# A change to a kernel

A Trainium2 kernel in raw Bass. Each change is traced through the code before it is run; then its result is given, and at the end why.

## The inputs

From the reference program:

~~~python
D_MODEL = 1024
BATCH = 1
SEQ = 512
DEPTH = 2
EPS = 1e-6
MLSTM_HEADS = 4
MLSTM_HEAD_DIM = 128
MLSTM_WIDTH = MLSTM_HEADS * MLSTM_HEAD_DIM
MLSTM_CHUNK = 128
CONV_GROUPS = 4
CONV_CH = D_MODEL // 2
CONV_K = 3
IN0_WIDTH = 4 * MLSTM_WIDTH + 2 * MLSTM_HEADS + 3 * CONV_CH
MIX0_WIDTH = MLSTM_WIDTH + CONV_CH
SB_HEADS = 16
SB_HEAD_DIM = D_MODEL // SB_HEADS
SB_BLOCK = 128
PEER_HEADS = 8
PEER_NKEYS = 128
PEER_EXPERTS = PEER_NKEYS * PEER_NKEYS
PEER_QDIM = 256
PEER_HALF = PEER_QDIM // 2
PEER_TOPK = 16
PEER_TOKEN_BLOCK = 128
kernel_name = "hybrid_mlstm_conv_stickbreak_peer"
_drawn_inputs = setup_inputs
def setup_inputs(seed: int = 0) -> dict:
    key = jax.random.key(seed)
    ks = iter(jax.random.split(key, 40))
    nrm = lambda shape, s: jax.random.normal(next(ks), shape, jnp.float32) * s
    gain = lambda n: 1.0 + 0.02 * jax.random.normal(next(ks), (n,), jnp.float32)
    D = D_MODEL
    inp = {}
    inp["x"] = nrm((BATCH, SEQ, D), 1.0)
    inp["c"] = nrm((BATCH, D), 1.0)
    inp["l0_ada_w"] = nrm((D, 6 * D), 0.2 * D ** -0.5)
    inp["l0_ada_b"] = nrm((6 * D,), 0.01)
    inp["l0_norm_mix"] = gain(D)
    inp["l0_w_in"] = nrm((D, IN0_WIDTH), D ** -0.5)
    inp["l0_b_igate"] = nrm((MLSTM_HEADS,), 0.5)
    inp["l0_b_fgate"] = jnp.linspace(3.0, 6.0, MLSTM_HEADS, dtype=jnp.float32) + nrm((MLSTM_HEADS,), 0.1)
    inp["l0_conv_w"] = nrm((CONV_K, CONV_CH), CONV_K ** -0.5)
    inp["l0_mlstm_norm"] = gain(MLSTM_WIDTH)
    inp["l0_w_out"] = nrm((MIX0_WIDTH, D), MIX0_WIDTH ** -0.5)
    inp["l0_norm_ffn"] = gain(D)
    inp["l0_peer_wq"] = nrm((D, PEER_HEADS * PEER_QDIM), D ** -0.5)
    inp["l0_peer_k1"] = nrm((PEER_NKEYS, PEER_HALF), PEER_HALF ** -0.5)
    inp["l0_peer_k2"] = nrm((PEER_NKEYS, PEER_HALF), PEER_HALF ** -0.5)
    inp["l0_peer_u"] = nrm((PEER_EXPERTS, D), D ** -0.5)
    inp["l0_peer_v"] = nrm((PEER_EXPERTS, D), PEER_HEADS ** -0.5)
    inp["l1_ada_w"] = nrm((D, 6 * D), 0.2 * D ** -0.5)
    inp["l1_ada_b"] = nrm((6 * D,), 0.01)
    inp["l1_norm_mix"] = gain(D)
    inp["l1_w_qkv"] = nrm((D, 3 * D), D ** -0.5)
    inp["l1_q_norm"] = gain(SB_HEAD_DIM)
    inp["l1_k_norm"] = gain(SB_HEAD_DIM)
    inp["l1_w_out"] = nrm((D, D), D ** -0.5)
    inp["l1_norm_ffn"] = gain(D)
    inp["l1_peer_wq"] = nrm((D, PEER_HEADS * PEER_QDIM), D ** -0.5)
    inp["l1_peer_k1"] = nrm((PEER_NKEYS, PEER_HALF), PEER_HALF ** -0.5)
    inp["l1_peer_k2"] = nrm((PEER_NKEYS, PEER_HALF), PEER_HALF ** -0.5)
    inp["l1_peer_u"] = nrm((PEER_EXPERTS, D), D ** -0.5)
    inp["l1_peer_v"] = nrm((PEER_EXPERTS, D), PEER_HEADS ** -0.5)
    return inp
def setup_inputs(seed=0):
    import zlib
    import numpy as np
    out = dict(_drawn_inputs(seed))
    spreads = {}
    factors = {'l0_b_igate': 43.312,
     'l0_mlstm_norm': 2.868,
     'l1_ada_b': 2.75,
     'l1_norm_mix': 3.281,
     'l1_q_norm': 6.577,
     'l1_k_norm': 6.454,
     'l1_norm_ffn': 10.156}
    for name, (base, spread) in spreads.items():
        noise = np.random.default_rng([zlib.crc32(name.encode()), seed]).standard_normal(out[name].shape)
        drawn = base * np.exp(spread * noise) if base else spread * noise
        out[name] = __import__('jax').numpy.asarray(drawn.astype(out[name].dtype))
    for name, factor in factors.items():
        out[name] = (out[name] * factor).astype(out[name].dtype)
    return out
~~~

## The kernel

This version passes the check below. Parts that the changes do not touch are left out, as marked.

~~~python
from contextlib import ExitStack
import concourse.bass as bass
from concourse import mybir
F32 = mybir.dt.float32
F32R = mybir.dt.float32r
BF16 = mybir.dt.bfloat16
U32 = mybir.dt.uint32
ALU = mybir.AluOpType
ACT = mybir.ActivationFunctionType
AX_X = mybir.AxisListType.X
ds = bass.ds
P = 128
SEQ = 512
D = 1024
DC = D // P
EPS = 1e-6
CH = SEQ // P
HEADS = 4
SB_HEADS = 16
HD = D // SB_HEADS
PH = 8
TOPK = 16
NKEYS = 128
V_AHEAD = 3
KEPT = 4
A_RING = 8
UNIT = 4
U_EARLY = 26
QUAD = 4
FETCHED = P
DENSE_T = SEQ - FETCHED
DENSE_C = DENSE_T // P
PICKS = PH * TOPK
U_ROWS, V_ROWS = 4, 4
QUADS = DENSE_T // QUAD
QUAD_FROM = U_EARLY * DC + 12
LOW_AHEAD = 2
BATCH = 48
PIECES = 4
NBATCH = DENSE_T // BATCH
BATCH_QUADS = BATCH // QUAD
def quad_step(q):
# ... lines 43 to 48 stand in the diff
    if n < ROWS_FROM:
        return range(0)
    return range(min(PICKS, 5 * (n - ROWS_FROM) // 4), min(PICKS, 5 * (n - ROWS_FROM + 1) // 4))
U_DOTS = max(rows_of(n).stop for n in range(U_EARLY, NKEYS))
Z_AT = PICKS - U_DOTS + 2
LOWEST = -3.0e38
PAIRS = ((0, 1, 16), (1, 3, 8), (3, 7, 4), (7, 15, 2), (15, 16, 1))
N_PAIRS = sum((end - first) * w for first, end, w in PAIRS)
PAIR_FROM = [sum((min(a, end) - min(a, first)) * w for first, end, w in PAIRS) for a in range(TOPK)]
MASKED = -1.0e30
HEADS_FROM = 13
ADA_FROM = 6
NO_SIGN = 0x7FFFFFFF
N_IN = 29
N_OUT = DC
N_WQ = 2 * PH
N_DENSE = 2 * NKEYS
N_QKV = 3 * DC
IN0 = 0
OUT0 = IN0 + N_IN
WQ0 = OUT0 + N_OUT
DENSE0 = WQ0 + N_WQ
QKV1 = DENSE0 + N_DENSE
OUT1 = QKV1 + N_QKV
WQ1 = OUT1 + N_OUT
DENSE1 = WQ1 + N_WQ
N_TILES = DENSE1 + N_DENSE
WQ = (WQ0, WQ1)
DENSE = (DENSE0, DENSE1)
OUTP = (OUT0, OUT1)
RING = 4
LEAD = 3
ADA = 6 * DC
def evacuators():
    dense = "a" * NKEYS + "n" * (NKEYS - DC) + "d" * DC
    layer = "d" * N_OUT + "a" * N_WQ + dense
    return "a" * N_IN + layer + "a" * N_QKV + layer
COUNTS = {"scores": N_WQ, "sc": N_WQ, "ranked": N_WQ, "gate_arg": 1, "gate_exp": 1, "ex": 3, "ex_tp": 3,
          "exT": 5, "hot": QUADS, "one": QUADS, "one_lo": QUADS, "gate_lo": 1, "g_mm": QUADS, "g_hi": QUADS, "g_out": QUADS, "stored0": 16 * PIECES * ((NBATCH + 1) // 2), "stored1": 16 * PIECES * (NBATCH // 2), "picked": 2,
          "h_rows": 1, "h_copied": 1, "v_row": 16 * PICKS // V_ROWS, "dotted": PICKS, "z_gel": 2,
          "added": PICKS, "acc": DENSE_C - 1, "y_rows": 2 * DENSE_C, "turned": DC,
          "gel_stored": 16 * (NKEYS // 4 - 1), "unit0": 16 * NKEYS // UNIT - 16, "unit1": 16 * NKEYS // UNIT, "product": NKEYS, "a_hi": NKEYS,
          "acted": NKEYS}
NORMS = ("n0", "f0", "n1", "f1")
NORM_COUNTS = {"sq": DC, "acc": DC, "sum": 1, "var": 1, "std": 1, "diag": 2, "rstd": 1, "y": DC, "hi": DC, "lo": DC}
SHIFT = {"n0": (0, 0), "f0": (0, 3 * DC), "n1": (1, 0), "f1": (1, 3 * DC)}
def counted(layer):
    return {name: n * layer for name, n in COUNTS.items()}
def normed(tag, name):
    return NORMS.index(tag) * NORM_COUNTS[name]
OUT_DOTS, V_DOTS, QKV_DOTS = 6, 18, 12
V_COL = OUT_DOTS
QKV_COL = V_COL + V_DOTS
OUT1_COL = QKV_COL + QKV_DOTS
N_ADA = 10 * DC
ADA_SPARE = 4
EVAC = evacuators()
assert len(EVAC) == N_TILES
def emptied(kind, t):
    return EVAC[:t + 1].count(kind)
def build(nc, stream, x_t, c, ada, ada_b, gains, gate_b, conv_w, mnorm, keys, qk_norm, u0, v0, u1, v1, out_t):
    ctx = ExitStack()
    base = -(-nc.sbuf_base // 64) * 64
    limit = nc.sbuf_usable_end
    place = [base]
    def sb(name, shape, dt=F32):
        size = mybir.dt.size(dt)
        for n in shape[1:]:
            size *= n
        t = nc.alloc_sbuf_tensor_at(name, shape, dt, offset=place[0])
        place[0] += -(-size // 64) * 64
        assert place[0] <= limit, (name, place[0], limit)
        return t
    ident = sb("ident", [P, P])
    identb = sb("identb", [P, P], BF16)
    ones = sb("ones", [P, P])
    mean = sb("mean", [P, 1])
    ones_r = sb("ones_r", [P, P], F32R)
    root_mean = sb("root_mean", [P, CH])
    halfones = sb("halfones", [P, P])
# ... lines 129 to 148 left out
    raw = sb("raw", [P, RING, D])
# ... lines 150 to 225 left out
    i16f = sb("i16f", [P, CH * PH, 2, TOPK])
    topv = sb("topv", [P, CH, PH, TOPK])
    topi = sb("topi", [P, CH, PH, TOPK], U32)
    ex = sb("ex", [P, 3, CH, PH, TOPK])
    red = sb("red", [P, CH, PH])
    ranked_end = place[0]
    place[0] = arena + N_WQ * SEQ * 4
    pos = sb("pos", [P, 2, CH * PH * TOPK], U32)
    fifteen = sb("fifteen", [P, CH * PH * TOPK], U32)
    i16d = sb("i16d", [P, CH * PH, 2, TOPK])
    place[0] = ranked_end
    assert place[0] <= limit - 4 * SEQ * 4
    place[0] = arena
    stage = sb("stage", [P, 2, NKEYS, BATCH])
    exT = sb("exT", [P, 2, DENSE_T])
    expert = sb("expert", [P, PICKS])
    gate_lo = sb("gate_lo", [P, DENSE_T])
    hot = sb("hot", [P, 2, 2, QUAD, NKEYS], F32R)
    gate_hi = hot[:, 0, 0].rearrange("p t e -> p (t e)")[:, 0:DENSE_T]
    place[0] = max(place[0], ranked_end)
    h_rows = sb("h_rows", [P, D])
    row_of = sb("row_of", [P, PICKS], U32)
    share = sb("share", [P, PICKS])
    z = sb("z", [P, PICKS])
    u_rows = sb("u_rows", [P, U_ROWS, D])
    assert place[0] <= limit - 4 * DENSE_T * 4 - (limit % 64)
    place[0] = arena
    y_rows = sb("y_rows", [P, DENSE_C, D])
    place[0] = hot_at
    plane = sb("plane", [P, 2, QUAD, 2, NKEYS], F32R)
    gel_at = limit - 4 * DENSE_T * 4 - (limit % 64)
    place[0] = gel_at
    gel = sb("gel", [P, 4, DENSE_T])
    place[0] = arena
    gates = sb("gates", [P, 2, NBATCH, UNIT, BATCH])
    gin = sb("gin", [P, 2, UNIT, DENSE_T])
    a_hi = sb("a_hi", [P, A_RING, DENSE_T], F32R)
    a_lo = sb("a_lo", [P, A_RING, DENSE_T], F32R)
    assert place[0] <= ranked_end
    place[0] = h_lo_at
    v_rows = sb("v_rows", [P, V_ROWS, D])
    place[0] = h_hi_at
    fetched = sb("fetched", [P, D])
    g_dram = [nc.dram_tensor(f"g_dram{l}", (NBATCH, P, NKEYS, BATCH), F32, kind="Internal").ap()
              for l in range(2)]
    gel_dram = [nc.dram_tensor(f"gel_dram{l}", (NKEYS, P, DENSE_T), F32, kind="Internal").ap() for l in range(2)]
    banks = ctx.enter_context(nc.psum_tensor("banks", [P, RING, SEQ], F32))
    bank = [banks[:, i, :] for i in range(RING)]
    gbank = [ctx.enter_context(nc.psum_tensor(f"gbank{i}", [P, QUAD, 2, NKEYS], F32)) for i in range(2)]
    misc = [gbank[i // 2][:, 2 * (i % 2):2 * (i % 2) + 2].rearrange("p t n e -> p (t n e)") for i in range(4)]
    keys_at = bank[2][:, 0:NKEYS]
    high_part = bank[2][:, NKEYS:]
    posf = gbank[1][:].rearrange("p (n t) m e -> p n (t m e)", n=2)
    sums = [[misc[2], misc[3]], [bank[2], bank[3]], [bank[0], bank[1]]]
    sems = {}
    def S(name):
        if name not in sems:
            sems[name] = ctx.enter_context(nc.semaphore(name))
        return sems[name]
    landed = [S(f"landed{i}") for i in range(RING)]
    split_hi, split_lo, tile_done = S("split_hi"), S("split_lo"), S("tile_done")
    emptied_sem = {"a": S("emptied_a"), "d": S("emptied_d")}
    def wait(eng, sem, value):
        if isinstance(value, int) and value <= 0:
            return
        eng.wait_ge(sem, value)
    def zq(h, j, n):
        b = (bank, misc)[h % 2][min(j, 2)]
        return b[:, 0:P] if j == 3 else b[:, n * P:]
    def obank(h):
        return (bank, misc)[h % 2][3]
    together = (1, 2, 4, 4)
    block = ctx.enter_context(nc.Block())
    @block.sync
    def _(sp_):
        def load(i, s):
            sp_.dma_start(raw[:, s, :], stream[ds(i * RING + s, 1), :, :].rearrange("a p n -> p (a n)")
                          ).then_inc(landed[s], 16)
        for k in range(DC):
            if k < RING:
# ... lines 306 to 319 stand in the diff
        def link(ins, n=[0]):
            n[0] += 1
            ins.then_inc(S("pool_link"), 1)
            pool.wait_ge(S("pool_link"), n[0])
        for dst, src in ((adab, ada_b), (gain, gains), (gateb, gate_b), (convw, conv_w), (mnormc, mnorm),
                         (keysT, keys), (qkn, qk_norm)):
            pool.dma_start(dst[:], src).then_inc(S("small_landed"), 16)
        for t, v in ((ident, 0.0), (identb, 0.0), (ones, 1.0), (mean, 1.0 / D), (halfones, 1.0), (negtri, -1.0),
                     (masked, MASKED), (causal, 1.0), (rowsel, 0.0)):
            last = pool.memset(t[:], v)
        link(last)
        for t in (ident, identb):
            pool.affine_select(out=t[:], in_=t[:], compare_op=ALU.not_equal, fill=1.0, base=0,
                               pattern=[[-1, P]], channel_multiplier=1)
        pool.affine_select(out=rowsel[:], in_=rowsel[:], compare_op=ALU.not_equal, fill=1.0, base=0,
                           pattern=[[-1, HEADS], [0, P]], channel_multiplier=1)
        for t in (negtri, masked):
            pool.affine_select(out=t[:], in_=t[:], compare_op=ALU.is_ge, fill=0.0, base=0,
                               pattern=[[-1, P]], channel_multiplier=1)
        pool.affine_select(out=causal[:], in_=causal[:], compare_op=ALU.is_ge, fill=0.0, base=0,
                           pattern=[[1, P]], channel_multiplier=-1)
        pool.affine_select(out=halfones[:, 0:HD], in_=halfones[:, 0:HD], compare_op=ALU.is_ge, fill=0.0,
                           base=HD - 1, pattern=[[0, HD]], channel_multiplier=-1)
        pool.affine_select(out=halfones[:, HD:], in_=halfones[:, HD:], compare_op=ALU.is_ge, fill=0.0,
                           base=-HD, pattern=[[0, HD]], channel_multiplier=1)
        pool.iota(iota[:], [[1, P]], base=0, channel_multiplier=0,
                  allow_small_or_imprecise_dtypes=True).then_inc(S("const_ready"), 1)
        def low(t, off=0):
            s = t % RING
            pool.wait_ge(split_hi, t + 1 + off)
            pool.tensor_tensor(w_lo[:, s, :], raw[:, s, :], w_hi[:, s, :].bitcast(F32),
                               ALU.subtract).then_inc(split_lo, 1)
        def lows(first, end):
            wait(pool, split_lo, first)
            rounds = (end - first) // RING
            with pool.Fori(0, rounds) as i:
                for t in range(first, first + RING):
                    low(t, i * RING)
            for t in range(first + rounds * RING, end):
                low(t)
        def u_fetch(layer, j):
            past = counted(layer)
            wait(pool, S("dotted"), past["dotted"] + j - U_ROWS + 1)
            pool.indirect_dma_start(u_rows[:, j % U_ROWS, :], None, (u0, u1)[layer],
                                    bass.IndirectOffsetOnAxis(ap=row_of[:, j:j + 1], axis=0)
                                    ).then_inc(S(f"u_row{layer}_{j % U_ROWS}"), 16)
        def v_fetch(layer, j):
            past = counted(layer)
            wait(pool, S("added"), past["added"] + j - V_ROWS + 1)
            pool.indirect_dma_start(v_rows[:, j % V_ROWS, :], None, (v0, v1)[layer],
                                    bass.IndirectOffsetOnAxis(ap=row_of[:, j:j + 1], axis=0)
                                    ).then_inc(S(f"v_row{j % V_ROWS}"), 16)
        def peer(layer):
            past = counted(layer)
            for n in range(U_EARLY, U_GATED):
                if n == U_EARLY:
                    pool.wait_ge(S("picked"), past["picked"] + 2)
                    for j in range(U_ROWS - 1):
                        u_fetch(layer, j)
                low(DENSE[layer] + n + LOW_AHEAD)
                for j in rows_of(n):
                    u_fetch(layer, j + U_ROWS - 1)
            for j in range(rows_of(U_GATED).start + U_ROWS - 1, min(PICKS, U_DOTS + U_ROWS - 1)):
                u_fetch(layer, j)
            pool.wait_ge(tile_done, DENSE[layer] + NKEYS)
            for j in range(PICKS):
                v_fetch(layer, j)
                if U_DOTS + U_ROWS - 1 + j < PICKS:
                    u_fetch(layer, U_DOTS + U_ROWS - 1 + j)
        lows(0, DENSE0 + U_EARLY + LOW_AHEAD)
        peer(0)
        lows(DENSE0 + 2 * NKEYS, DENSE1 + U_EARLY + LOW_AHEAD)
        peer(1)
    @block.scalar
    def _(act):
        def high(t, off=0):
            if t >= N_TILES:
                return
            s = t % RING
            act.wait_ge(landed[s], 16 * (t // RING + 1) + off * (16 // RING))
            wait(act, tile_done, t - RING + 1 + off)
            act.activation(w_hi[:, s, :], raw[:, s, :], ACT.Copy).then_inc(split_hi, 1)
# ... lines 402 to 412 left out
        def ada_load(n, off=0):
            wait(act, S("ada_used"), n - 1 + off)
            src = ada[ds(2 * DC + n + off, 1), :, :].rearrange("a p n -> p (a n)")
# ... lines 416 to 420 left out
        def spare_load(tile, col, first, i):
            if i >= ADA_SPARE:
                act.wait_ge(S("ada_used"), 4 * DC + col + i - ADA_SPARE + 1)
            b = (first + i) % ADA_SPARE
# ... lines 425 to 475 left out
        for m in range(N_IN):
# ... lines 477 to 485 left out
            which, k = divmod(m - 1, 4)
# ... lines 487 to 500 left out
            if HEADS_FROM <= m < N_IN - 1:
                head_work(*divmod(m - HEADS_FROM, 4))
# ... lines 503 to 520 left out
                    for i in range(ADA_SPARE):
                        spare_load(ada_out, (0, OUT1_COL)[layer], (0, OUT_DOTS + QKV_DOTS)[layer], i)
                elif layer == 0 and m == 4 or layer and m < 5:
                    for i in range(2):
                        spare_load(ada_out, (0, OUT1_COL)[layer], (0, OUT_DOTS + QKV_DOTS)[layer],
                                   ADA_SPARE + i + (2 * m - 2 if layer else 0))
        def peer(layer):
            past = counted(layer)
            norm(f"f{layer}")
            def scores_out(m):
                act.wait_ge(S("scores"), past["scores"] + m + 1)
                act.activation(sc[:, m, :, :], misc[m % 2][:].rearrange("p (c n) -> p c n", c=CH),
                               ACT.Copy).then_inc(S("sc"), 1)
            for m in range(N_WQ):
                t = WQ[layer] + m
                high(t + LEAD)
                act.wait_ge(tile_done, t + 1)
                wait(act, S("scores"), past["scores"] + m - 1)
                act.activation(qs[:, m % 2, :], bank[t % RING][:], ACT.Copy
                               ).then_inc(emptied_sem["a"], 1)
                if m:
                    scores_out(m - 1)
            scores_out(N_WQ - 1)
            t0 = DENSE[layer]
            stored = [S(f"gel_stored{s}") for s in range(4)]
            def u_tile(n, off=0, quads=()):
                t, s = t0 + n, n % 4
                high(t + LEAD, off)
                for q in quads:
                    gates_high(q)
                    if q + 2 < QUADS:
                        low_planes(q + 2)
                act.wait_ge(tile_done, t + 1 + off)
                wait(act, stored[s], past["gel_stored"] + 16 * (n // 4) + off * 4)
                act.activation(gel[:, s, :], bank[t % 2][:, 0:DENSE_T], ACT.Gelu).then_inc(emptied_sem["a"], 1)
                if n >= NKEYS - KEPT:
                    return
                act.wait_ge(emptied_sem["a"], emptied("a", t) + off)
                act.dma_start(gel_dram[layer][ds(n + off, 1)].rearrange("a p t -> p (a t)"), gel[:, s, :]
                              ).then_inc(stored[s], 16)
            for n in range(4):
                u_tile(n)
            act.wait_ge(S("h_rows"), past["h_rows"] + 1)
            for n in range(2):
                last = act.activation(h_rows[:, n * SEQ:(n + 1) * SEQ], misc[2 + n][:], ACT.Copy)
            last.then_inc(S("h_copied"), 1)
            first = 16
            with act.Fori(0, (first - 4) // 4) as i:
                for n in range(4, 8):
                    u_tile(n, i * 4)
            for n in range(first, first + 4):
                u_tile(n)
            act.wait_ge(S("gate_arg"), past["gate_arg"] + 1)
            act.activation(ex[:, 2, :, :], ex[:, 2, :, :], ACT.Exp).then_inc(S("gate_exp"), 1)
            for n in range(first + 4, U_EARLY):
                u_tile(n)
            act.wait_ge(S("ex_tp"), past["ex_tp"] + 3)
            for n in range(2):
                act.activation(exT[:, n, :], misc[n][:, 0:DENSE_T], ACT.Copy).then_inc(S("exT"), 1)
            act.activation(gate_hi, misc[2][:, 0:DENSE_T], ACT.Copy).then_inc(S("exT"), 1)
            act.activation(keys_at, iota[:], ACT.Copy).then_inc(S("exT"), 1)
            act.wait_ge(S("exT"), past["exT"] + 3)
            act.activation(high_part, gate_hi.bitcast(F32), ACT.Copy).then_inc(S("exT"), 1)
            def low_planes(q):
                if q == 0:
                    act.wait_ge(S("gate_lo"), past["gate_lo"] + 1)
                act.wait_ge(S("hot"), past["hot"] + q + 1)
                for u in range(QUAD):
                    last = act.activation(plane[:, q % 2, u, 1, :], hot[:, q % 2, 1, u, :].bitcast(F32), ACT.Copy,
                                          scale=gate_lo[:, QUAD * q + u:QUAD * q + u + 1])
                last.then_inc(S("one_lo"), 1)
            def gates_high(q):
                b, o = q // BATCH_QUADS, QUAD * (q % BATCH_QUADS)
                act.wait_ge(S("g_mm"), past["g_mm"] + q + 1)
                if b >= 2 and o == 0:
                    act.wait_ge(S(f"stored{b % 2}"), past[f"stored{b % 2}"] + 16 * PIECES * (b // 2))
                act.activation(stage[:, b % 2, :, o:o + QUAD], gbank[q % 2][:, :, 0].rearrange("p t e -> p e t"),
                               ACT.Copy).then_inc(S("g_hi"), 1)
            def store_piece(b, i):
                own = slice(i * NKEYS // PIECES, (i + 1) * NKEYS // PIECES)
# ... lines 601 to 616 stand in the diff
                act.activation(a_hi[:, n % A_RING, :], x, ACT.Copy).then_inc(S("a_hi"), 1)
            low_planes(0)
            low_planes(1)
            batch_at = {quad_step(BATCH_QUADS * b + BATCH_QUADS - 1) // DC + 1: b for b in range(NBATCH)}
            for n in range(U_EARLY, NKEYS):
                u_tile(n, quads=[q for q in range(QUADS) if quad_step(q) // DC == n])
                for i in range(PIECES):
                    if n - i in batch_at and (i == 0 or batch_at[n - i] < NBATCH - 1):
                        store_piece(batch_at[n - i], i)
# ... lines 626 to 638 stand in the diff
            for s in range(4):
                act.wait_ge(stored[s], past["gel_stored"] + 16 * (NKEYS // 4 - 1))
            def gelu_rows(n):
                own = slice(n * Z_HALF, Z_HALF if n == 0 else PICKS)
                act.wait_ge(S("dotted"), past["dotted"] + own.stop)
                act.activation(z[:, own], z[:, own], ACT.Gelu).then_inc(S("z_gel"), 1)
            for v in range(NKEYS):
                if v == 0:
                    gelu_rows(0)
                if v == Z_AT:
# ... lines 649 to 656 stand in the diff
                    v_ada_load(v // 7)
            def summed(c):
                if c < DENSE_C - 1:
                    act.wait_ge(S("acc"), past["acc"] + c + 1)
                else:
                    act.wait_ge(tile_done, t0 + 2 * NKEYS)
            for c in range(DENSE_C):
                summed(c)
                act.activation(y_rows[:, c, 0:SEQ], sums[c][0][:], ACT.Copy).then_inc(S("y_rows"), 1)
            if layer == 0:
                for k in range(DC):
                    square("n1", k, (emptied_sem["d"], emptied("d", t0 + 2 * NKEYS - DC + k)))
        projected_out(0)
        peer(0)
        norm("n1")
        def root(m):
            act.wait_ge(S("qk_var"), m + 1)
            act.activation(qrs[:], qrs[:], ACT.Sqrt).then_inc(S("qk_std"), 1)
        def v_out(k):
            act.wait_ge(S("av_tp"), k + 1)
            act.activation(av[:, :, k * P:(k + 1) * P], misc[k % 2][:].rearrange("p (c n) -> p c n", c=CH),
                           ACT.Copy).then_inc(S("av_out"), 1)
        for m in range(N_QKV):
            t = QKV1 + m
            high(t + LEAD)
            act.wait_ge(tile_done, t + 1)
            if m < 2 * DC:
                wait(act, S("qk_done"), m - 1)
                act.activation(qsq[:, m % 2, :], bank[t % RING][:], ACT.Square)
                act.activation(qf[:, m % 2, :], bank[t % RING][:], ACT.Copy
                               ).then_inc(emptied_sem["a"], 1)
            else:
                if m < 2 * DC + 2:
                    act.wait_ge(S("qk_done"), m - 1)
                wait(act, S("av_tp"), m - 2 * DC - 1)
                act.activation(qf[:, m % 2, :], bank[t % RING][:], ACT.Copy
                               ).then_inc(emptied_sem["a"], 1)
            if 1 <= m <= 2 * DC:
                root(m - 1)
            if m > 2 * DC:
                v_out(m - 2 * DC - 1)
            if 2 * DC - ADA_SPARE <= m < 2 * DC:
                spare_load(ada_mid, QKV_COL, OUT_DOTS, m - 2 * DC + ADA_SPARE)
            elif 2 * DC + 2 <= m < 2 * DC + 6:
                for i in range(2):
                    spare_load(ada_mid, QKV_COL, OUT_DOTS, ADA_SPARE + 2 * (m - 2 * DC - 2) + i)
        v_out(DC - 1)
        act.preload_act_table_set("natural_log_exp_and_others")
        act.activation(negtri_r[:], negtri[:], ACT.Copy)
        act.activation(negones_r[:], ones[:], ACT.Copy, scale=-1.0).then_inc(S("neg"), 1)
        def sticks(h):
            for j in range(CH):
                act.wait_ge(S("z_abs"), CH * h + j + 1)
                zs = sp[:, h % 2, j, j * P:]
                act.activation(zs, zs, ACT.Exp, scale=-1.0).then_inc(S("z_exp"), 1)
                act.wait_ge(S("z_exp"), CH * h + j + 1)
                act.activation(zs, zs, ACT.Ln, bias=1.0).then_inc(S("z_ln"), 1)
        def stick_highs(h):
            wait(act, S("logw"), CH * h)
            for j in range(CH):
                act.wait_ge(S("sp"), CH * h + j + 1)
                act.activation(sp_hi[:, j, j * P:], sp[:, h % 2, j, j * P:], ACT.Copy
                               ).then_inc(S("sp_hi"), 1)
        def weights(h):
            for j in range(CH):
                act.wait_ge(S("logw"), CH * h + together[j])
                wait(act, S("att_out"), h)
                act.activation(att[:, j, j * P:], zq(h, j, j), ACT.Exp).then_inc(S("att"), 1)
        def mixed(h):
            o = HD * (h % 2)
            act.wait_ge(S("att_out"), h + 1)
            act.activation(h_hi[o:o + HD, h // 2, :], obank(h)[o:o + HD, :], ACT.Copy
                           ).then_inc(S("o_hi"), 1)
        sticks(0)
        stick_highs(0)
        for h in range(SB_HEADS):
            if h + 1 < SB_HEADS:
                sticks(h + 1)
            if h:
                mixed(h - 1)
# ... lines 737 to 742 left out
        for m in range(DC):
            act.wait_ge(emptied_sem["d"], emptied("d", N_TILES - 1) - DC + m + 1)
            act.dma_start(out_t[:, m, :], xT[:, m, :]).then_inc(S("out_stored"), 16)
    @block.tensor
    def _(pe):
        def tile(t, hi, lo, off=0, ready=None, width=SEQ, more=None):
            b = bank[t % RING]
            pe.wait_ge(split_lo, t + 1 + off)
            if t >= RING:
                k = EVAC[t - RING]
                pe.wait_ge(emptied_sem[k], emptied(k, t - RING) + off)
# ... lines 754 to 767 left out
        def u_tile(t, off=0, ready=None):
            pe.wait_ge(split_lo, t + 1 + off)
            pe.wait_ge(emptied_sem["a"], emptied("a", t - 2) + off)
# ... lines 771 to 780 left out
        def v_tile(layer, v):
            t = DENSE[layer] + NKEYS + v
            past = counted(layer)
            pe.wait_ge(split_lo, t + 1)
            pe.wait_ge(S("acted"), past["acted"] + v + 1)
# ... lines 786 to 789 left out
            for c in range(DENSE_C):
                own = slice(c * P, (c + 1) * P)
                ah, al = a_hi[:, v % A_RING, own], a_lo[:, v % A_RING, own]
# ... lines 793 to 799 left out
        def turn_sums(layer):
            past = counted(layer)
            pe.wait_ge(S("added"), past["added"] + PICKS)
            pe.wait_ge(S("y_rows"), past["y_rows"] + 2 * DENSE_C)
            for k in range(DC):
                if k >= 4:
                    pe.wait_ge(emptied_sem["d"], emptied("d", DENSE[layer] + 2 * NKEYS - DC + k - 4))
                own = slice(k * P, (k + 1) * P)
                for c in range(CH):
                    rows = y_rows[:, c, own] if c < DENSE_C else fetched[:, own]
# ... lines 810 to 821 left out
        def begin(t):
            pe.wait_ge(split_lo, t + 1)
            if t >= RING:
                pe.wait_ge(emptied_sem[EVAC[t - RING]], emptied(EVAC[t - RING], t - RING))
        def highs(t, k, first):
            w = slice(k * P, (k + 1) * P)
            pe.matmul(bank[t % RING][:], w_hi[:, t % RING, w], h_hi[:, k, :], start=first, stop=False)
# ... lines 829 to 867 left out
        def head_work(h, step):
# ... lines 869 to 892 left out
            elif step == 2:
# ... lines 894 to 896 left out
                for b, vn, st, done in ((misc[1], lambda k: ones[:], P, "den"),
# ... lines 898 to 904 left out
                    last.then_inc(S(done), 1)
# ... lines 906 to 910 left out
        for m in range(N_IN):
# ... lines 912 to 936 left out
            if m >= HEADS_FROM:
                head_work(*divmod(m - HEADS_FROM, 4))
# ... lines 939 to 951 left out
        def peer(layer):
            past = counted(layer)
# ... lines 954 to 969 left out
            t0 = DENSE[layer]
# ... lines 971 to 980 left out
            with pe.Fori(0, (U_EARLY - 4) // 4) as i:
                for n in range(4, 8):
                    u_tile(t0 + n, off=i * 4)
# ... lines 984 to 1084 left out
    def _(dve):
# ... lines 1086 to 1090 left out
        def ada_dot(n, dst, off=0):
            s = n % 2
            dve.wait_ge(S(f"ada{s}"), 16 * (n // 2 + 1) + (off * 8))
# ... lines 1094 to 1103 left out
        def biased(first, end):
            return dve.tensor_tensor(mod[:, 1, first:end], mod[:, 1, first:end], adab[:, 1, first:end], ALU.add)
# ... lines 1106 to 1139 left out
        def x_update(t, m, n, off=0, width=SEQ):
            dve.wait_ge(tile_done, t + 1 + off)
            if emptied("d", t) > DC:
                dve.wait_ge(emptied_sem["d"], emptied("d", t) - DC + off)
# ... lines 1144 to 1294 left out
        for m in range(11, N_IN):
# ... lines 1296 to 1300 left out
            if m >= HEADS_FROM:
                head_work(*divmod(m - HEADS_FROM, 4))
# ... lines 1303 to 1328 left out
        def peer(layer):
            past = counted(layer)
# ... lines 1331 to 1354 left out
            def choose(h):
                at = 0
                for first, end, w in PAIRS:
                    n = end - first
                    last = dve.tensor_tensor(
                        cand[:, :, at:at + n * w].rearrange("p c (a b) -> p c a b", a=n),
                        v16[:, :, h, 0, first:end].unsqueeze(3).to_broadcast([P, CH, n, w]),
# ... lines 1362 to 1411 left out
            def low(t, off=0):
                s = t % RING
                dve.wait_ge(split_hi, t + 1 + off)
                dve.tensor_tensor(w_lo[:, s, :], raw[:, s, :], w_hi[:, s, :].bitcast(F32),
                                  ALU.subtract).then_inc(split_lo, 1)
            def one_hots(q):
                tok = slice(QUAD * q, QUAD * q + QUAD)
                full = [P, 2, QUAD, NKEYS]
                if q >= 2:
                    dve.wait_ge(S("g_mm"), past["g_mm"] + q - 1)
                dve.tensor_tensor(hot[:, q % 2], keys_at.unsqueeze(1).unsqueeze(1).to_broadcast(full),
                                  exT[:, 0:2, tok].unsqueeze(3).to_broadcast(full),
# ... lines 1424 to 1442 left out
            def add_row(j):
                if j in (0, Z_HALF):
                    own = slice(j, PICKS if j else Z_HALF)
                    dve.wait_ge(S("z_gel"), past["z_gel"] + (2 if j else 1))
                    link(dve.tensor_tensor(share[:, own], share[:, own], z[:, own], ALU.mult))
# ... lines 1448 to 1456 left out
            def product(n, off=0):
                u, j = n // UNIT, n % UNIT
                if j == 0:
                    dve.wait_ge(S(f"unit{u % 2}"), past[f"unit{u % 2}"] + 32 * (u // 2 + 1) - (0 if u % 2 else 16))
                x = gin[:, u % 2, j, :]
                if n < KEPT:
                    dve.wait_ge(emptied_sem["a"], emptied("a", DENSE[layer] + NKEYS - KEPT + n))
                    x = gel[:, n % 4, :]
                dve.tensor_tensor(x.rearrange("p (b t) -> p b t", b=NBATCH),
                                  x.rearrange("p (b t) -> p b t", b=NBATCH),
                                  gates[:, u % 2, :, j, :], ALU.mult).then_inc(S("product"), 1)
            def a_low(n, off=0):
                hi, lo = a_hi[:, n % A_RING, :], a_lo[:, n % A_RING, :]
                dve.wait_ge(S("a_hi"), past["a_hi"] + n + 1 + off)
                x = gel[:, n % 4, :] if n < KEPT else gin[:, n // UNIT % 2, n % UNIT, :]
                dve.tensor_tensor(lo, x, hi.bitcast(F32), ALU.subtract
                                  ).then_inc(S("acted"), 1)
            q = 0
            for n in range(U_EARLY, NKEYS):
                if n == U_GATED:
                    dve.wait_ge(split_lo, DENSE[layer] + U_GATED + LOW_AHEAD)
                if n >= U_GATED:
                    low(DENSE[layer] + n + LOW_AHEAD)
# ... lines 1480 to 1489 left out
            for v in range(NKEYS):
                if v + LOW_AHEAD < NKEYS:
                    low(DENSE[layer] + NKEYS + v + LOW_AHEAD)
# ... lines 1493 to 1501 left out
            def summed(c):
                if c < DENSE_C - 1:
                    dve.wait_ge(S("acc"), past["acc"] + c + 1)
                else:
                    dve.wait_ge(tile_done, DENSE[layer] + 2 * NKEYS)
# ... lines 1507 to 1509 left out
            for k in range(DC):
                t = DENSE[layer] + 2 * NKEYS - DC + k
# ... lines 1512 to 1525 left out
        for m in range(2 * DC):
# ... lines 1527 to 1531 left out
            which, k = divmod(m, DC)
# ... lines 1533 to 1576 left out
def kernel(**inputs):
# ... lines 1578 to 1583 left out
    def expert_tiles(u, v):
        ut = u.reshape(P, NKEYS, DC, P).transpose(1, 3, 2, 0).reshape(NKEYS, P, D)
        vt = np.roll(v.reshape(P, NKEYS, D).transpose(1, 0, 2), KEPT, 0)
# ... lines 1587 to 1594 left out
    stream = np.concatenate(
# ... lines 1596 to 1599 left out
    data = {
        "stream": stream,
# ... lines 1602 to 1620 left out
~~~

## The check

Each version is built for the chip and then run in the instruction-level simulator with its race detector on. The run must end, and the outputs must be finite and agree with the reference within bounds. A version can fail by a data race, a semaphore race, a deadlock, NaN or inf, wrong values, a read of memory that it has not written, or a refusal by the build. The simulator fills memory that was never written with NaN and refuses most reads of bytes that still belong to an earlier tile.

## Change 1, to the kernel above

~~~diff
--- before.py
+++ after.py
@@ -43,6 +43,7 @@
     return QUAD_FROM + 15 * q // 2
 U_GATED = quad_step(QUADS - 1) // DC + 1
 FIRST_UNIT_AT = U_GATED + 4
+UNIT_LEAD = 6
 ROWS_FROM = U_EARLY + 1
 Z_HALF = 96
 def rows_of(n):
@@ -306,14 +307,46 @@
                 load(0, k)
             sp_.dma_start(ada_first[:, k, :, :], ada[0:2 * DC].rearrange("(s k) p n -> k p s n", s=2)[k]
                           ).then_inc(S(f"ada_first{k}"), 16)
-        full = N_TILES // RING
-        with sp_.Fori(1, full) as i:
-            for s in range(RING):
-                sp_.wait_ge(split_lo, i * RING + s - RING + 1)
-                load(i, s)
-        for t in range(full * RING, N_TILES):
-            sp_.wait_ge(split_lo, t - RING + 1)
-            load(full, t - full * RING)
+        def load_after(t, off=0):
+            sp_.wait_ge(split_lo, t - RING + 1 + off)
+            sp_.dma_start(raw[:, t % RING, :], stream[ds(t + off, 1), :, :].rearrange("a p n -> p (a n)")
+                          ).then_inc(landed[t % RING], 16)
+        def loads(first, end):
+            rounds = (end - first) // RING
+            with sp_.Fori(0, rounds) as i:
+                for t in range(first, first + RING):
+                    load_after(t, i * RING)
+            for t in range(first + rounds * RING, end):
+                load_after(t)
+        def load_unit(layer, u):
+            past = counted(layer)
+            if u >= 2:
+                sp_.wait_ge(S("acted"), past["acted"] + UNIT * (u - 1))
+            own = ds((u * UNIT - KEPT) % NKEYS, UNIT)
+            sp_.dma_start(gates[:, u % 2, :, :, :], g_dram[layer].rearrange("b p e t -> p b e t")[
+                :, :, own, :]).then_inc(S(f"unit{u % 2}"), 16)
+            if u * UNIT >= KEPT:
+                if u == 2:
+                    for s in range(4):
+                        sp_.wait_ge(S(f"gel_stored{s}"), past["gel_stored"] + 16 * (NKEYS // 4 - 1))
+                sp_.dma_start(gin[:, u % 2, :, :], gel_dram[layer].rearrange("e p t -> p e t")[
+                    :, own, :]).then_inc(S(f"unit{u % 2}"), 16)
+        done = RING
+        for layer in range(2):
+            past, v0_ = counted(layer), DENSE[layer] + NKEYS
+            loads(done, DENSE[layer] + FIRST_UNIT_AT + UNIT_LEAD)
+            for s in range(2):
+                sp_.wait_ge(S(f"stored{s}"), past[f"stored{s}"] + 16 * PIECES * ((NBATCH + 1 - s) // 2))
+            for s in range(4):
+                sp_.wait_ge(S(f"gel_stored{s}"), past["gel_stored"] + 16 * (2 * UNIT // 4))
+            for u in range(2):
+                load_unit(layer, u)
+            for t in range(DENSE[layer] + FIRST_UNIT_AT + UNIT_LEAD, v0_ + NKEYS):
+                u, r = divmod(t - v0_ + 1, UNIT)
+                if r == 0 and 2 <= u < NKEYS // UNIT:
+                    load_unit(layer, u)
+                load_after(t)
+            done = v0_ + NKEYS
         sp_.wait_ge(S("out_stored"), 16 * DC)
     @block.gpsimd
     def _(pool):
@@ -601,16 +634,6 @@
                 act.wait_ge(S("g_out"), past["g_out"] + BATCH_QUADS * (b + 1))
                 act.dma_start(g_dram[layer][b][:, own].rearrange("p e t -> p (e t)"),
                               stage[:, b % 2, own, :].rearrange("p e t -> p (e t)")).then_inc(S(f"stored{b % 2}"), 16)
-            def load_unit(u, off=0):
-                if not isinstance(off, int) or u >= 2:
-                    act.wait_ge(S("acted"), past["acted"] + UNIT * (u - 1) + off * UNIT)
-                b = u % 2
-                own = ds((u * UNIT - KEPT) % NKEYS, UNIT)
-                act.dma_start(gates[:, b, :, :, :], g_dram[layer].rearrange("b p e t -> p b e t")[
-                    :, :, own, :]).then_inc(S(f"unit{b}"), 16)
-                if u * UNIT >= KEPT:
-                    act.dma_start(gin[:, b, :, :], gel_dram[layer].rearrange("e p t -> p e t")[
-                        :, own, :]).then_inc(S(f"unit{b}"), 16)
             def a_high(n, off=0):
                 x = gel[:, n % 4, :] if n < KEPT else gin[:, n // UNIT % 2, n % UNIT, :]
                 act.wait_ge(S("product"), past["product"] + n + 1 + off)
@@ -626,13 +649,6 @@
                 if batch_at.get(n) == NBATCH - 1:
                     for i in range(1, PIECES):
                         store_piece(NBATCH - 1, i)
-                if n == FIRST_UNIT_AT:
-                    for s in range(2):
-                        act.wait_ge(S(f"stored{s}"), past[f"stored{s}"] + 16 * PIECES * ((NBATCH + 1 - s) // 2))
-                    for s in range(4):
-                        act.wait_ge(stored[s], past["gel_stored"] + 16 * (2 * UNIT // 4))
-                    for u in range(2):
-                        load_unit(u)
                 m = n - NKEYS + V_AHEAD
                 if m >= 0:
                     a_high(m)
@@ -649,8 +665,6 @@
                     gelu_rows(1)
                 high(t0 + NKEYS + v + LEAD)
                 n = v + V_AHEAD
-                if n % UNIT == 0 and n // UNIT + 1 < NKEYS // UNIT:
-                    load_unit(n // UNIT + 1)
                 if n < NKEYS:
                     a_high(n)
                 if layer == 0 and v % 7 == 0 and v // 7 < V_DOTS:
~~~

### Trace

1. The hunks in order.
 - Constants: `UNIT_LEAD = 6`.
 - SP block: the one stream loop becomes `load_after`/`loads`, touching `raw`, `landed`, `split_lo`. `load_unit` moves here, touching `gates`, `gin`, `g_dram`, `gel_dram`, `unit0/1`, with waits on `acted`, `stored0/1` and `gel_stored0..3`.
 - Scalar block: `load_unit` removed.
 - Scalar block, `n == FIRST_UNIT_AT`: the waits on `stored0/1` and on `stored[s]` (32), and units 0 and 1, removed.
 - Scalar block, v loop: `load_unit(n // UNIT + 1)` removed.

2. Constants. `DENSE_T` = 384, `QUADS` = 96, `NBATCH` = 8, `QUAD_FROM` = 220. `quad_step(95)` = 220 + 712 = 932, and 932 // 8 = 116, so `U_GATED` = 117 and `FIRST_UNIT_AT` = 121. The first SP split point is `DENSE + 127`. `DENSE0` = 53, `DENSE1` = 357, `N_TILES` = 613.

3. Is every stream tile loaded once, into the right slot? Tiles 0..3 come from the kept `load(0, k)`.
 - `loads(4, 180)` runs 44 rounds with t = 4..7 and off 0..172, with no remainder. The first wait is `split_lo` >= 1, the value of the old code at i = 1, s = 0.
 - The static loop covers 180..308.
 - `loads(309, 484)` runs 43 rounds over 309..480, then 481..483. The static loop covers 484..612, which ends at `N_TILES`.
 - The slot `t % RING` ignores off, but off is a multiple of 4, so it is exact. Tile 309 goes to slot 1, and Scalar waits for `landed[1]` >= 16 * 78. Slot 1's loads are tiles 1, 5, ..., 309, which is 78 of them.
 - Reloading a slot waits for the split of tile t - 4. That `low` waited for `split_hi`, so both readers of `raw` are finished. Closed.

4. Are the unit counts what `product` expects? Unit 0 issues only gates, since `u * UNIT >= KEPT` is false: `unit0` = 16. Unit 1 issues two DMAs: `unit1` = 32. Unit 2 brings `unit0` to 48, and `product(8)` waits for 32 * 2 - 16 = 48. Unit 31 brings `unit1` to 512, matching COUNTS 16 * 32; `unit0` ends at 496, matching 512 - 16. The two DMAs of one unit share a semaphore, which the Trainium skill's DMA page warns about for partial waits. Here the wait is for the sum of both, and the next unit of that parity starts only after `acted`, so no later increment can fill the count. Closed.

5. Are the DRAM bytes written before SP reads them? `stored0` and `stored1` are each waited to 16 * 4 * 4 = 256, the total for four batches of four pieces, so all of `g_dram` has landed. Unit 1 reads `gel_dram` rows 0..3. `gel_stored{s}` >= 32 covers n = s and s + 4, and each store on one semaphore is issued only after the previous count was awaited in `u_tile`, so 32 cannot be met by a mixture. Unit 2 waits for 16 * 31 = 496, which is every row up to 123. Unit 31 reads rows 120..123. Unit 0's `own` starts at (-4) % 128 = 124, gates only. For layer 1 the bases are 256 and 496, the totals of layer 0. Closed.

6. What do `gates` and `gin` overwrite? From `arena`: `gates` takes 2*8*4*48*4 = 12288 bytes and `gin` 2*4*384*4 = 12288, together 24576, exactly `stage[:, 0]` (128*48*4 = 24576). `a_hi` and `a_lo`, 12288 each, cover `stage[:, 1]`. The writers of `stage` finish before the store DMAs, and SP waits for those DMAs' full count before unit 0. The SP-side overlay is ordered.

7. The removed Scalar wait also protected `a_hi` against the reads of `stage[:, 1]` by batch 7's stores. Can `a_high(0)`, at n = 125, write while these are still reading? Scalar no longer waits for `stored1` after batch 5's reuse wait. `a_high` has `act.wait_ge(S("product"), past["product"] + n + 1 + off)`. `product(0)` waits for `unit0` >= past + 16. Only SP's unit 0 DMA gives that increment, and it is issued after SP passed `stored0` and `stored1` at 256. The chain stored1, SP, unit0, Vector, product, Scalar is complete. `a_lo` follows through `a_hi`. Closed by `product`'s wait on `unit`.

8. Can a unit load overwrite a slot still in use? `load_unit(2)` waits for `acted` >= 4, so n = 0..3 are finished; `load_unit(3)` waits for 8 and `load_unit(31)` for 120, which ends unit 29, the last user of slot 1. `acted` comes from `a_low(n)`, which waited for `a_hi` n + 1, itself after `product(n)`. Scalar's read of `gin` and Vector's reads of `gates` and `gin` are all behind it. Closed.

9. Does SP's single queue now make a cycle at the first units? It waits for the stores before issuing tile 127. Batch 7's store is at Scalar n = 117, where the highest `high` is tile 120; tiles through 126 are issued before the wait. The load of 126 needs tile 122 split, which Scalar starts with `high` at n = 119. Tile 127 is needed at n = 124. Units 0 and 1 have no `acted` wait. No edge returns.

10. And in the v loop? `r == 0` at t = v0 + 4u - 1. For u = 2, `load_unit(2)` stands before tile v0 + 7 and needs `acted` >= 4, hence `a_high(3)` at Scalar v = 0, after `high(v0 + 3)`. Tiles through v0 + 6 are already issued. The 496 waits need stores through n = 123, issued before v = 0. In general `acted` 4(u-1) needs `a_high(4u-5)`, after `high(v0 + 4u - 5)`, while tiles through v0 + 4u - 2 are issued. Vector's v-loop order of `product` and `a_low` is left out. But the old Scalar code waited for the same `acted` value at v = 4u - 7, before `a_high(4u-4)` and with `high` only through v0 + 4u - 4, and ended; the hidden order is untouched. The new wait holds back only later tiles, so it demands less. u = 31 stands at v0 + 123, a middle u = 16 at v0 + 63; the same margins hold. Unit u is issued ahead of tile v0 + 4u - 1, so a `product(4u)` placed near that tile's split does not need a load behind it.

11. Does layer 0's last unit collide with `y_rows` at `arena`? Scalar writes `y_rows` after `acc` or `tile_done`. Each `v_tile` waits for `acted` v + 1, and that work followed Vector's wait on the unit DMAs. The printed waits order the last unit load before the overlay.

12. Build legality: both unit DMAs are plain SBUF/DRAM copies with no cast, and the Trainium skill's DMA page places plain copies on SP or ACT alike. Gates have 128 * 8 runs of 192 elements, far from the descriptor limit. `ds` takes the same forms as elsewhere, `load` is still defined for the first tiles, and Scalar's `stored` list remains in use. No buffer was added.

13. Weighing: the riskiest new access is Scalar's `a_hi` write over `stage[:, 1]` without its own `stored1` wait, closed by the unit0-to-product chain. Second is SP's queue cycle, closed by the tile positions in steps 9 and 10. Some Vector lines are unseen, which leaves a small risk. The forecast is that the version passes.

Verdict before the run: it passes the check (chance of passing: 92 in 100).

### Result

The version passed the check. It also gave the right result on a Trainium2 chip.

## Why change 1 passed

A near version produced NaN or inf:

~~~text
NonfiniteError: gel_dram0 has 196608 nan elements, 100%
~~~

From that version to this one:

~~~diff
--- before.py
+++ after.py
@@ -344,5 +344,5 @@
             for t in range(DENSE[layer] + FIRST_UNIT_AT + UNIT_LEAD, v0_ + NKEYS):
                 u, r = divmod(t - v0_ + 1, UNIT)
-                if r == 0 and u >= 2:
+                if r == 0 and 2 <= u < NKEYS // UNIT:
                     load_unit(layer, u)
                 load_after(t)
~~~

The place easiest to break was the upper end of the new unit loop. At the last stream tile, t = v0_ + 127, `divmod(t - v0_ + 1, UNIT)` gives u = 32, r = 0, though units run 0 to 31. The line `if r == 0 and 2 <= u < NKEYS // UNIT:` skips it.

The near version called `load_unit(layer, 32)`. There `own` starts at (128 - 4) % 128 = 124, so the `gin` DMA reads rows 124 to 127 of `gel_dram`. The Scalar loop never stores those rows: `if n >= NKEYS - KEPT: return` leaves before the DMA, and they stay in `gel`. Four rows of 128 * 384 elements are 196608, exactly the message's count, all NaN because the simulator fills unwritten memory with NaN. With the guard the last read is unit 31, rows 120 to 123, covered by the wait for 496 on each `gel_stored` semaphore.

The deciding rule comes from the code (which rows are stored) and from the check's stated NaN fill. Not run: the extra unit would also raise `unit0` to 528 against the expected 496, which would meet layer 1's first wait, 512, early.

The trace in hindsight. The forecast was right. Steps 5 and 7 decided it: the full store counts, and stored1, SP, unit0, `product`, `a_high`.

Step 7 is false in "Scalar no longer waits for `stored1` after batch 5's reuse wait": `gates_high` waits again at batch 7's first quad, for 16 * 4 * 3 = 192. That covers batches 1, 3 and 5, so batch 7's stores still need the chain.

Step 10 stopped at u = 31, tile v0 + 123, and no step tried t = v0_ + 127, where the guard matters.

Steps 10 and 11 rest partly on left-out Vector or tensor lines. The simulator pass, and the right result on a chip, settle the doubt about a queue cycle there.

To carry over. When per-unit loads move into a loop over tiles, evaluate the unit index at the loop's last tile and check that the old upper bound came along, especially where an offset such as `- KEPT` puts an extra unit on rows that are never stored.
